# A change to a kernel

A Trainium2 kernel in raw Bass. Each change is traced through the code before it is run; then its result is given, and at the end why.

## The inputs

From the reference program:

~~~python
D_MODEL = 1024
BATCH = 1
SEQ = 256
DEPTH = 2
DEC_BATCH = 8
DEC_SEQ = 8
PAST_LEN = 1024
PAGE_SIZE = 128
N_EVEN = (DEPTH + 1) // 2
N_ODD = DEPTH // 2
D_A = D_MODEL // 2
DH_A = 64
H_A = D_A // DH_A
R_DECAY = 64
R_ICLR = 64
R_GATE = 128
A_PROJ = 3 * D_A + R_DECAY + R_ICLR + R_GATE
GN_EPS = 64e-5
D_B = D_MODEL // 2
H_B = 4
C_B = D_B // H_B
CHUNK = 128
D_C = D_MODEL // 2
H_C = 8
DH_C = D_C // H_C
CONV_W = 4
LRU_C = 8.0
D_D = D_MODEL // 2
H_D = 8
DH_D = D_D // H_D
DILATED = ((128, 1), (512, 4), (2048, 16))
WINDOW_MAX = 2048
ATT_BLOCK = 128
N_BUCKETS = 32
BUCKET_MAX_DIST = WINDOW_MAX
NEG_BIG = -1e30
N_GROUPS = 4
EXP_PER_GROUP = 4
N_EXPERTS = N_GROUPS * EXP_PER_GROUP
TOP_K_INNER = 2
D_EXPERT = 512
NORM_EPS = 1e-6
kernel_name = 'hybrid_rwkv7_gmlp_rglru_dilated_hmoe_step'
~~~

The reference program's inputs, by name, type and shape:

~~~text
x_prompt: float32 [1, 256, 1024]
x_sample: float32 [8, 8, 1024]
state_wkv: float32 [1, 8, 8, 64, 64]
state_shift: float32 [1, 8, 1792]
state_conv: float32 [1, 8, 3, 512]
state_rglru: float32 [1, 8, 512]
cache_k: float32 [1, 8, 1024, 8, 64]
cache_v: float32 [1, 8, 1024, 8, 64]
norm_mix: float32 [2, 1024]
norm_ffn: float32 [2, 1024]
norm_final: float32 [1024]
w_in_even: float32 [1, 1024, 2816]
w_out_even: float32 [1, 1024, 1024]
shift_mu: float32 [1, 1792]
decay_w0: float32 [1, 512]
decay_up: float32 [1, 64, 512]
iclr_a0: float32 [1, 512]
iclr_up: float32 [1, 64, 512]
gate_up: float32 [1, 128, 512]
key_k: float32 [1, 512]
key_a: float32 [1, 512]
bonus_r_k: float32 [1, 8, 64]
lnx_g: float32 [1, 512]
lnx_b: float32 [1, 512]
sgu_norm_g: float32 [1, 512]
sgu_norm_b: float32 [1, 512]
sgu_w: float32 [1, 4, 128, 128]
sgu_b: float32 [1, 4, 128]
w_in_odd: float32 [1, 1024, 2560]
w_out_odd: float32 [1, 1024, 1024]
conv_w: float32 [1, 4, 512]
conv_b: float32 [1, 512]
rgate_w: float32 [1, 8, 64, 64]
rgate_b: float32 [1, 512]
igate_w: float32 [1, 8, 64, 64]
igate_b: float32 [1, 512]
lru_lambda: float32 [1, 512]
rel_bias: float32 [32, 8]
router_group_w: float32 [2, 1024, 4]
router_group_b: float32 [2, 4]
router_expert_w: float32 [2, 1024, 16]
router_expert_b: float32 [2, 16]
exp_w_gate: float32 [2, 16, 1024, 512]
exp_w_up: float32 [2, 16, 1024, 512]
exp_w_down: float32 [2, 16, 512, 1024]
~~~

## The kernel

This version passes the check below. Parts that the changes do not touch are left out, as marked.

~~~python
from collections import namedtuple
from contextlib import ExitStack
import concourse.bass as bass
from concourse import mybir
F32 = mybir.dt.float32
F32R = mybir.dt.float32r
ALU = mybir.AluOpType
ACT = mybir.ActivationFunctionType
AX = mybir.AxisListType.X
P = 128
D = 1024
KT = D // P
# ... lines 13 to 18 left out
NE = 16
# ... lines 20 to 28 left out
MOE_CHUNKS = NE * EXPERT_CHUNKS
# ... lines 30 to 34 left out
AT_IN1 = AT_MOE0 + MOE_CHUNKS
AT_OUT1 = AT_IN1 + IN1_CHUNKS
AT_MOE1 = AT_OUT1 + OUT_CHUNKS
STREAM = AT_MOE1 + MOE_CHUNKS
# ... lines 39 to 50 left out
    at, out = 0, {}
# ... lines 52 to 83 left out
    return max(at for at in PHASES if at <= c)
# ... lines 85 to 101 left out
def decoder_layers(nc, ins, outs, stop=None):
    with ExitStack() as ctx:
# ... lines 104 to 106 left out
        def S(name):
            if name not in made:
                made[name] = ctx.enter_context(nc.semaphore(name))
            return made[name]
# ... lines 111 to 119 left out
        small = sb("small", [P, 380])
# ... lines 121 to 139 left out
        y_parts = overlay("y_parts", 20096, [P, 2, D], F32R)
        ps = ctx.enter_context(nc.psum_tensor("ps", [P, 8, 512], F32))
# ... lines 142 to 163 left out
        lt = small[:, 0:60].rearrange("p (a b) -> p a b", a=3)
        ra = small[:, 60:120].rearrange("p (a b) -> p a b", a=3)
        rb = small[:, 120:180].rearrange("p (a b) -> p a b", a=3)
        rc = small[:, 180:240].rearrange("p (a b) -> p a b", a=3)
        rs = small[:, 288:324].rearrange("p (a b) -> p a b", a=12)
        eps_norm = small[:, 324:325]
        eps_gn = small[:, 325:326]
# ... lines 171 to 185 left out
        def heads_of(at, n=64, low=False):
            v = w_space[:, at:at + 8 * n] if low else arena[:, at:at + 8 * n]
            return v.rearrange("p (s t) -> p s t", s=8)
        def work_set(at, low=False):
# ... lines 190 to 204 left out
        w_end = small[:, 330:378].rearrange("p (a b) -> p a b", a=HT)
# ... lines 206 to 208 left out
        roots, rinv = small[:, 60:87], small[:, 87:114]
        gn_root, gn_rinv = small[:, 114:138], small[:, 138:162]
        mu_left, key_left, zero = small[:, 162:176], small[:, 176:180], small[:, 326:327]
        gates_rstd = state_flat[:, 192:243].rearrange("p (a b) -> p a b", a=3)
        gates_tok, rstd_tok = gates_rstd[:, :, 0:16], gates_rstd[:, :, 16:17]
        sums_sq = state_flat[:, 243:249].rearrange("p (h a) -> p h a", h=2)
        rms_base, rms_root = state_flat[:, 249:252], state_flat[:, 252:255]
# ... lines 216 to 250 left out
        def tile_product(eng, bank, slot, m, x_hi, x_lo, follow=False):
# ... lines 252 to 261 left out
        def norm_act(eng, i, split, ready=None, between=None):
# ... lines 263 to 271 left out
        def norm_root(eng, i):
            eng.wait_ge(S("norm_ms"), i + 1)
            eng.activation(s_root, ps[:, 2 if i == 2 else 0, 0:T], ACT.Sqrt, bias=eps_norm, scale=1.0 / D).then_inc(S("norm_root"), 1)
# ... lines 275 to 305 left out
        def dense_products(eng, at):
# ... lines 307 to 326 left out
            def down(c, e, it=None):
                eng.wait_ge(S("hid_lo_made"), e + 1 + (0 if it is None else it))
                for half in range(2):
                    chunk_ready(c + half, it)
                    for m in range(HT):
                        if half and (e + 1) % NE:
                            eng.wait_ge(S("down_added"), 2 * HT * e + m + 1 + (0 if it is None else 2 * HT * it))
                        elif half:
                            eng.wait_ge(S("final_added"), KT * (e // NE) + m + 1)
                        mm = half_product(eng, 4 + m, W_RING + (c - at + half) % 2, m, hid_hi, hid_lo, 0, True, True)
                        mm.then_inc(S("tile_done"), 1)
            return gate, up, down
# ... lines 339 to 379 left out
        def moe_pe(eng, layer, at, rest=lambda begun: None):
# ... lines 381 to 406 left out
        def dense_pe(eng, layer, at):
            ni, e0 = 1 + 2 * layer, NE * layer
            gate, up, down = dense_products(eng, at)
# ... lines 410 to 426 left out
            with eng.Fori(0, NE - 1) as it:
                gate(at + 4, e0 + 1, it)
                down(at + 6, e0, it)
                up(at + 8, e0 + 1, it)
            down(at + MOE_CHUNKS - 2, e0 + NE - 1)
            if layer:
                eng.wait_ge(S("final_added"), 2 * KT)
                for n in range(2):
                    for i in range(3):
                        turn_rows(eng, i, n, True).then_inc(S("rows_done"), 1)
            for name, n in (("turned_route", 4), ("gathered", 8), ("hid_turned", NE), ("moved", 32)):
                eng.sem_inc(S(name), n)
        def moe_act(eng, layer, at):
            first, second = HALF_BANKS[layer]
            if layer:
                tensor_did(eng, "s_out3")
                eng.activation(small[:, 327:328], eps_norm, ACT.Sqrt)
# ... lines 444 to 448 left out
            def squared(n):
                a, b = TOKEN_TILES[n % 3]
                eng.wait_ge(S("x_turned"), 6 * layer + n + 1)
                eng.activation(tok_lo[n // 3][0:b - a, n % 3, :], ps[0:b - a, first[n % 3], :], ACT.Square, accum_out=sums_sq[0:b - a, n // 3, n % 3:n % 3 + 1])\
                   .then_inc(S("squared"), 1)
# ... lines 454 to 457 left out
            for n in range(3):
                squared(n)
# ... lines 460 to 468 left out
            for n in range(3, 6):
                squared(n)
            eng.wait_ge(S("rms_base"), layer + 1)
            for i, (a, b) in enumerate(TOKEN_TILES):
                eng.wait_ge(S("squared"), 6 * layer + 4 + i)
                eng.activation(rms_root[0:b - a, i:i + 1], sums_sq[0:b - a, 1, i:i + 1], ACT.Sqrt, bias=rms_base[0:b - a, i:i + 1], scale=1.0 / D)\
# ... lines 475 to 487 left out
        def dense_split_hi(eng, at, c, it=None):
# ... lines 489 to 492 left out
        def dense_split_lo(eng, at, c, it=None):
# ... lines 494 to 533 left out
        def front_dve(eng, layer, at, i):
# ... lines 535 to 540 left out
            elif i == HT + 1:
                for n in range(3):
                    token_low(eng, layer, n)
                eng.wait_ge(S("squared"), 6 * layer + 3)
                eng.tensor_scalar(rms_base, sums_sq[:, 0, :], 1.0 / D, 1e-6, ALU.mult, ALU.add).then_inc(S("rms_base"), 1)
# ... lines 546 to 553 left out
        def moe_dve(eng, layer, at):
# ... lines 555 to 562 left out
            next_reads(eng, eng.reciprocal(rstd_tok, rms_root.unsqueeze(2)))
            raw_tok, bias = ps[:, second[0], 0:60].rearrange("p (a b) -> p a b", a=3), ps[:, second[0], 64:84]
            eng.tensor_tensor(lt[:, 0:2, :], raw_tok[:, 0:2, :], rstd_tok[:, 0:2, :].broadcast_to((P, 2, 20)), ALU.mult)
            next_reads(eng, eng.tensor_tensor(lt[0:64, 2, :], raw_tok[0:64, 2, :], rstd_tok[0:64, 2, :].broadcast_to((64, 20)), ALU.mult))
# ... lines 567 to 633 left out
        def dense_dve(eng, layer, at):
# ... lines 635 to 652 left out
            def add_down(e, it=None, c=None):
                done = "down_added" if it is not None else "final_added"
                for m in range(2 * HT):
                    more = 0 if it is None else 2 * HT * it
                    eng.wait_ge(S("tile_done"), tile(at + MOE_CHUNKS - 2 if it is None else at + 6, m) + (0 if it is None else EXPERT_TILES * it))
# ... lines 658 to 690 left out
        flag = small[:, 378:379].bitcast(mybir.dt.int32)
        tok_hi = overlay("tok_hi", 0, [P, 3, D], F32R)
# ... lines 693 to 710 left out
        LAST_DOWN = AT_MOE0 + MOE_CHUNKS - 1
# ... lines 712 to 719 left out
        final_w, y_rows = overlay("final_w", 0, [P, D], F32)[:, :], overlay("y_rows", D, [P, 3, D], F32)[:, :, :]
        def turn_rows(eng, i, n, stop=False):
            a, b = TOKEN_TILES[i]
            for k in range(HT):
                mm = eng.matmul(ps[0:b - a, FINAL_BANK[i][n], P * k:P * k + P], xt[:, HT * n + k, a:b], ident, start=(k == 0),
                                stop=(stop and k == HT - 1), skip_group_check=True)
            return mm
        def expert_chunk(at, e):
            return at + (EXPERT_CHUNKS * e - 2 if e else 0)
        def sorted_pe(eng, layer, at):
# ... lines 730 to 752 left out
            def down(c, e, between=None, halves=(0, 1), at_k={}):
                hh, hl = hid_parts(layer, e)
                eng.wait_ge(S("hid_lo_made"), e0 + e + 1)
                for n in halves:
                    if e % 4 == 0 and 4 * layer + e // 4:
                        eng.wait_ge(S("y_kept"), 2 * (4 * layer + e // 4 - 1) + n + 1)
                    if c + n == LAST_DOWN:
                        eng.wait_ge(S("last_parts"), 2)
                    else:
                        eng.wait_ge(S("w_lo_made"), c + n + 1)
                    hi, lo = (v(W_SLOT[c + n]).rearrange("p (k n) -> p k n", k=4) for v in (hi_slot, lo_slot))
                    out = ps[:, DOWN_BANK + n, :]
                    for k in range(HT):
                        if (n, k) in at_k:
                            at_k[n, k]()
                        if c + n == LAST_DOWN and k == 2:
                            eng.wait_ge(S("w_lo_made"), AT_IN1 + 1)
                        eng.matmul(out, hh[:, k, :], hi[:, k, :], start=(e % 4 == 0 and k == 0), stop=False)
                        eng.matmul(out, hh[:, k, :], lo[:, k, :], start=False, stop=False)
                        mm = eng.matmul(out, hl[:, k, :], hi[:, k, :], start=False, stop=(e % 4 == 3 and k == HT - 1))
                    mm.then_inc(S("tile_done"), 4)
                    if n == 0 and between is not None:
                        between()
            def gather():
                def part(k, i):
                    a, b = TOKEN_TILES[i]
                    cols = slice(P * k, P * k + P)
                    eng.matmul(ps[:, k, :], tok_hi[0:b - a, i, cols], select_r[0:b - a, i, :], start=(i == 0), stop=False)
                    mm = eng.matmul(ps[:, k, :], tok_lo[k // HT][0:b - a, i, P * (k % HT):P * (k % HT) + P], select_r[0:b - a, i, :], start=False, stop=(i == 2))
                    if i == 2:
                        mm.then_inc(S("gathered"), 1)
                eng.wait_ge(S("tok_low"), 6 * layer + 6)
                for i in range(3):
                    eng.wait_ge(S("select_made"), 3 * layer + i + 1)
                    for k in range(HT):
                        part(k, i)
                for k in range(HT, KT):
                    for i in range(3):
                        part(k, i)
            def scatter(q, ks):
                for k in ks:
                    eng.wait_ge(S("y_kept"), 2 * (4 * layer + q) + k // 4 + 1)
                    if k >= 3 and q == 3:
                        eng.wait_ge(S("final_added"), KT * layer + k - 2)
                    elif k >= 3:
                        eng.wait_ge(S("down_added"), 2 * HT * e0 + 32 * q + 4 * (k - 2))
                    out = ps[:, MOVE_BANK + k % 3, 0:T]
                    eng.matmul(out, y_hi[:, P * k:P * k + P], slot_rows[q], start=True, stop=False)
                    eng.matmul(out, y_lo[:, P * k:P * k + P], slot_rows[q], start=False, stop=True).then_inc(S("moved"), 1)
            def place_rows(g):
                bank = ROUTE_BANK[g]
                eng.wait_ge(S("x_lo_made"), KT * layer + bank + 1)
                eng.wait_ge(S("gates_tok"), layer + 1)
                for i, (a, b) in enumerate(TOKEN_TILES):
                    eng.transpose(ps[:, bank, a:b], select[0:b - a, i, g, :], ident[0:b - a, 0:b - a])
                for i, (a, b) in enumerate(TOKEN_TILES):
                    mm = eng.matmul(ps[:, bank, T:PG], select[0:b - a, i, g, :], gates_rstd[0:b - a, i, :], start=(i == 0), stop=(i == 2))
                mm.then_inc(S("turned_route"), 1)
            gather()
            place_rows(0)
            for e in range(NE):
                q, i = e // 4, e % 4
                c = expert_chunk(at, e)
                if e0 + e:
                    eng.wait_ge(S("silu_made"), HT * (e0 + e))
                product(c, q, GATE_BANK, (lambda: turn(e - 1)) if e else None)
                late = layer == 0 and e == NE - 1
                if e:
                    down(c + 2, e - 1, halves=(0,) if late else (0, 1))
                if e0 + e:
                    eng.wait_ge(S("hid_made"), e0 + e)
                if e == 0:
                    eng.wait_ge(S("route_kept"), 4 * layer + 1)
                product(c + (4 if e else 2), q, UP_BANK, (lambda: place_rows(e + 1)) if e < 3 else None)
                if q and i < 3:
                    scatter(q - 1, SCATTERED[i + 1])
            if layer == 0:
                down(at + MOE_CHUNKS - 6, NE - 2, halves=(1,), at_k={(1, 2): lambda: turn(NE - 1)})
                def scatter_first():
                    eng.wait_ge(S("down_added"), 2 * HT * e0 + 96)
                    scatter(3, range(3))
                down(at + MOE_CHUNKS - 2, NE - 1, at_k={(1, 3): scatter_first})
                scatter(3, range(3, 6))
                eng.wait_ge(S("w_lo_made"), AT_IN1 + 1)
                for k in range(KT):
                    first_tiles(eng, k)
                    if k < 2:
                        scatter(3, (6 + k,))
            else:
                eng.wait_ge(S("down_added"), 2 * HT * e0 + 96)
                for i, n in ((0, 0), (0, 1), (1, 0)):
                    turn_rows(eng, i, n)
# ... lines 845 to 858 stand in the diff
            e0 = NE * layer
            def hid_split(e):
                eng.wait_ge(S("hid_turned"), e0 + e + 1)
                eng.activation(hid_parts(layer, e)[0], ps[:, TURN_BANK, :].rearrange("p (k n) -> p k n", k=HT), ACT.Copy).then_inc(S("hid_hi_made"), 1)
            def y_keep(q, half):
                c = expert_chunk(at, 4 * q + 4) + 2 if q < 3 else at + MOE_CHUNKS - 2
                eng.wait_ge(S("tile_done"), tiles_through(c + half))
                if q and half == 0:
                    eng.wait_ge(S("moved"), 32 * layer + 8 * q)
                eng.activation(y_hi[:, 512 * half:512 * half + 512], ps[:, DOWN_BANK + half, :], ACT.Copy).then_inc(S("y_hi_kept"), 1)
            def gathered_hi(k):
                eng.wait_ge(S("gathered"), KT * layer + k + 1)
                eng.activation(x_hi[k], ps[:, k, :], ACT.Identity, bias=zero, scale=par(f"norm_ffn{layer}", k)).then_inc(S("x_hi_made"), 1)
            def route_kept(g):
                eng.wait_ge(S("turned_route"), 4 * layer + g + 1)
                eng.activation(slot_rows[g], ps[:, ROUTE_BANK[g], 0:T], ACT.Copy)
                eng.activation(slot_gates[:, g, :], ps[:, ROUTE_BANK[g], T:PG], ACT.Copy).then_inc(S("route_kept"), 1)
            split_hi(eng, at + 2)
            group_exp(eng, layer)
            for k in range(4):
                gathered_hi(k)
            pair_exp(eng, layer)
            for k in range(4, KT):
                gathered_hi(k)
            route_kept(0)
            split_hi(eng, at + 3)
            for e in range(NE):
                q, i = e // 4, e % 4
                c = expert_chunk(at, e)
                if e:
                    hid_split(e - 1)
                last = at + MOE_CHUNKS
                todo = [n for n in range(c + 4, c + (10 if e else 8)) if n < last]
                if layer == 0 and e == NE - 1:
                    todo[3] = AT_IN1
                for n in todo[0:1]:
                    split_hi(eng, n)
                eng.wait_ge(S("tile_done"), tiles_through(c + 1))
                if i == 0:
                    eng.wait_ge(S("route_kept"), 4 * layer + q + 1)
                eng.activation(h_tok_hid, ps[:, GATE_BANK, :], ACT.Silu, scale=slot_gates[:, q, NE:NE + 1]).then_inc(S("silu_made"), HT)
                for n in todo[1:3]:
                    split_hi(eng, n)
                if q and i == 0:
                    y_keep(q - 1, 0)
                    y_keep(q - 1, 1)
                for n in todo[3:4]:
                    split_hi(eng, n)
                for n in todo[4:]:
                    split_hi(eng, n)
                if e < 3:
# ... lines 910 to 916 stand in the diff
                hi, raw_ = hi_slot(W_SLOT[LAST_DOWN]), raw_chunk(LAST_DOWN)
                eng.wait_ge(S(f"raw_loaded{RAW_SLOT[LAST_DOWN]}"), 16 * RAW_LOADS[LAST_DOWN])
                eng.wait_ge(S("tile_done"), tiles_through(LAST_DOWN - 2))
                eng.activation(last_half(hi, 0), last_half(raw_, 0), ACT.Copy).then_inc(S("last_parts"), 1)
                eng.activation(last_half(hi, 1), last_half(raw_, 1), ACT.Copy).then_inc(S("w_hi_made"), 1)
                y_keep(3, 0)
                mix1_raw_hi(eng, 0)
                y_keep(3, 1)
                for k in range(1, KT):
                    mix1_raw_hi(eng, k)
            for name, n in (("norm_sq", 4), ("norm_root", 1), ("norm_hi", 2), ("gates_ch", 1), ("gate_rows", NE)):
                eng.sem_inc(S(name), n)
        def sorted_dve(eng, layer, at):
            e0 = NE * layer
            def hid_split(e):
                eng.wait_ge(S("hid_hi_made"), e0 + e + 1)
                hi, lo = hid_parts(layer, e)
                eng.tensor_tensor(lo, ps[:, TURN_BANK, :].rearrange("p (k n) -> p k n", k=HT), hi, ALU.subtract).then_inc(S("hid_lo_made"), 1)
            def add(q, ks):
                for k in ks:
                    eng.wait_ge(S("moved"), 32 * layer + 8 * q + k + 1)
                    mm = eng.tensor_tensor(xt[:, k, :], xt[:, k, :], ps[:, MOVE_BANK + k % 3, 0:T], ALU.add)
                    if q < 3:
                        mm.then_inc(S("down_added"), 4)
                    else:
                        mm.then_inc(S("final_added"), 1)
            def y_keep_lo(q, half):
                eng.wait_ge(S("y_hi_kept"), 2 * (4 * layer + q) + half + 1)
                cols = slice(512 * half, 512 * half + 512)
                eng.tensor_tensor(y_lo[:, cols], ps[:, DOWN_BANK + half, :], y_hi[:, cols], ALU.subtract).then_inc(S("y_kept"), 1)
            def gathered_lo(k):
                eng.wait_ge(S("x_hi_made"), KT * layer + k + 1)
                eng.scalar_tensor_tensor(x_lo[k], ps[:, k, :], par(f"norm_ffn{layer}", k), x_hi[k], ALU.mult, ALU.subtract).then_inc(S("x_lo_made"), 1)
            eng.sem_inc(S("gated"), NE)
            expert_choice(eng, layer)
            for k in range(4):
                gathered_lo(k)
            expert_gates(eng, layer)
            eng.tensor_tensor(gates_tok, gates_tok, rstd_tok.broadcast_to((P, 3, 16)), ALU.mult).then_inc(S("gates_tok"), 1)
            for k in range(4, KT):
                gathered_lo(k)
            split_lo(eng, at + 2)
            split_lo(eng, at + 3)
            for e in range(NE):
                q, i = e // 4, e % 4
                c = expert_chunk(at, e)
                if e:
                    hid_split(e - 1)
                if q:
                    add(q - 1, SCATTERED[i])
                last = at + MOE_CHUNKS
                todo = [n for n in range(c + 4, c + (10 if e else 8)) if n < last]
                if layer == 0 and e == NE - 1:
                    todo[3:4] = []
                ahead = 5 if e else 2
                for n in todo[0:ahead][0:3]:
                    split_lo(eng, n)
                if q and i == 0:
                    y_keep_lo(q - 1, 0)
                    y_keep_lo(q - 1, 1)
                for n in todo[3:ahead]:
                    split_lo(eng, n)
                if e == NE - 1 and layer == 0:
                    eng.wait_ge(S("w_hi_made"), AT_IN1)
                    eng.tensor_tensor(lo_slot(W_SLOT[AT_IN1]), raw_chunk(AT_IN1), hi_slot(W_SLOT[AT_IN1]), ALU.subtract).then_inc(S("w_lo_made"), 1)
                if i == 0:
                    eng.wait_ge(S("route_kept"), 4 * layer + q + 1)
                eng.wait_ge(S("silu_made"), HT * (e0 + e + 1))
                eng.wait_ge(S("tile_done"), tiles_through(c + (3 if e == 0 else 4 if layer == 0 and e == NE - 1 else 5)))
                eng.scalar_tensor_tensor(h_tok_hid, h_tok_hid, slot_gates[:, q, e:e + 1], ps[:, UP_BANK, :], ALU.mult, ALU.mult).then_inc(S("hid_made"), 1)
                for n in todo[ahead:]:
                    split_lo(eng, n)
            hid_split(NE - 1)
            if layer == 0:
                hi, lo, raw_ = hi_slot(W_SLOT[LAST_DOWN]), lo_slot(W_SLOT[LAST_DOWN]), raw_chunk(LAST_DOWN)
                eng.wait_ge(S("last_parts"), 1)
                eng.tensor_tensor(last_half(lo, 0), last_half(raw_, 0), last_half(hi, 0), ALU.subtract).then_inc(S("last_parts"), 1)
                eng.wait_ge(S("w_hi_made"), AT_IN1 + 1)
                eng.tensor_tensor(last_half(lo, 1), last_half(raw_, 1), last_half(hi, 1), ALU.subtract).then_inc(S("w_lo_made"), 1)
                y_keep_lo(3, 0)
                add(3, range(3))
                mix1_raw_lo(eng, 0)
                y_keep_lo(3, 1)
                for k in range(3, KT):
                    add(3, (k,))
                    mix1_raw_lo(eng, k - 2)
                for k in range(KT - 2, KT):
                    mix1_raw_lo(eng, k)
            else:
                y_keep_lo(3, 0)
                y_keep_lo(3, 1)
                eng.sem_inc(S("final_added"), KT)
            eng.sem_inc(S("down_added"), 32)
            for name, n in (("norm_rstd", 1), ("norm_h", KT), ("norm_lo", 2)):
                eng.sem_inc(S(name), n)
        sq_left = [overlay(f"sq_left{n}", 6144 - LOW + 512 * n, [P, 512], F32)[:, :] for n in range(6)]
        def final_rows(n):
            a, b = TOKEN_TILES[n % 3]
            return b - a, ps[0:b - a, FINAL_BANK[n % 3][n // 3], :], y_rows[0:b - a, n % 3, 512 * (n // 3):512 * (n // 3) + 512]
        def final_act(eng):
            def root(i):
                m = final_rows(i)[0]
                eng.wait_ge(S("rms_base"), 3)
# ... lines 1020 to 1051 stand in the diff
                if i % 2 == 0:
                    eng.wait_ge(S("w_lo_made"), c + 1)
                if i >= 8:
                    eng.wait_ge(S(f"{n}_taken"), i - 7)
                mm = tile_product(eng, i % 8, W_SLOT[c], i % 2, h_hi, h_lo)
                mm.then_inc(S("tile_done"), 1)
        def out_proj_act(eng, at, done=0):
            for c in range(done, OUT_CHUNKS):
                split_hi(eng, at + c)
        def out_proj_dve(eng, n, at, done=0):
            for c in range(done, 2):
                split_lo(eng, at + c)
            for i in range(KT):
                eng.wait_ge(S("tile_done"), tile(at, i))
                eng.tensor_tensor(xt[:, i, :], xt[:, i, :], ps[:, i, 0:T], ALU.add).then_inc(S(f"{n}_taken"), 1)
                if i in (1, 3):
                    split_lo(eng, at + 2 + i // 2)
                front_dve(eng, 1, AT_MOE1, i)
        R_T, K_T, V_T = xs[:, 0:4, :], xs[:, 4:8, :], xs[:, 8:12, :]
        flat = lambda v: v.rearrange("p a b -> p (a b)")
        def prompt_sample(v, lead=0):
            return v[:, 0:TP], v[:, TP:T].rearrange("p (b s) -> p b s", b=NB)
        IN0_BANK = [n % 4 for n in range(2 * IN0_CHUNKS)]
        MIXED = [sum(i < A_TILES for i in IN0_ORDER[:n + 1]) for n in range(2 * IN0_CHUNKS)]
        K_MIXED, R_MIXED, V_MIXED = 6, 10, 14
        SPANS = ((0, 0), (P, 0), (T - P, 64))
        def mix0_act(eng):
            eng.wait_ge(S("constants_set"), 2)
            for q in range(4):
                eng.wait_ge(S(f"x_loaded{q // 2}"), 16)
                eng.activation(squares(0)[:, 2 * q:2 * q + 2, :], xt[:, 2 * q:2 * q + 2, :], ACT.Square).then_inc(S("norm_sq"), 1)
            split_hi(eng, AT_IN0)
            norm_root(eng, 0)
            split_hi(eng, AT_IN0 + 1)
            norm_split_hi(eng, 0)
            eng.wait_ge(S("small_loaded"), 16 * 7)
            eng.wait_ge(S("mix0_vector"), MIX0_VECTOR["left_made"])
            def lora_in():
                eng.wait_ge(S("shift_mixed"), 1)
                eng.activation(xs[0:64, 12, :], xs[0:64, 12, :], ACT.Tanh).then_inc(S("lora_in"), 1)
            def gate_in():
                eng.wait_ge(S("shift_mixed"), 2)
                eng.activation(xs[:, 13, :], xs[:, 13, :], ACT.Sigmoid).then_inc(S("lora_in"), 1)
            def sgu_squares():
                eng.wait_ge(S("mix0_vector"), MIX0_VECTOR["sgu_centred"])
                eng.activation(sq_gv, gv, ACT.Square).then_inc(S("sgu_sq"), 1)
            def decay():
                for j in range(HT):
                    eng.wait_ge(S("lora_done"), j + 1)
                    eng.activation(s1[:, j, :], ps[:, 4 + j, 0:T], ACT.Sigmoid, bias=par("decay_w0", j)).then_inc(S("decay_sig"), 1)
            def iclr():
                for j in range(HT):
                    eng.wait_ge(S("lora_done"), HT + j + 1)
                    eng.activation(s4[:, j, :], ps[:, 4 + j, 0:T], ACT.Sigmoid, bias=par("iclr_a0", j)).then_inc(S("iclr_made"), 1)
            def key_squares():
                for j in range(HT):
                    eng.wait_ge(S("shift_mixed"), K_MIXED - HT + j + 1)
                    eng.activation(s6[:, j, :], K_T[:, j, :], ACT.Square, scale=par("key_k", j)).then_inc(S("kk_sq"), 1)
            def key_factor():
                eng.wait_ge(S("iclr_made"), HT)
                for j in range(HT):
                    eng.activation(s5[:, j, :], s4[:, j, :], ACT.Identity, bias=key_left[:, j:j + 1], scale=par("key_a", j)).then_inc(S("key_factor"), 1)
            def roots_made():
                eng.wait_ge(S("mix0_vector"), MIX0_VECTOR["roots_in"])
                eng.activation(roots, roots, ACT.Sqrt).then_inc(S("roots_made"), 1)
            def decays(i):
                eng.wait_ge(S("mix0_vector"), MIX0_VECTOR["log_prev"])
                to, src, scale = ((s3, s2, -0.6065306597126334), (s1, s1, -0.6065306597126334), (s2, s2, 0.6065306597126334))[i]
                eng.activation(to, src, ACT.Exp, scale=scale).then_inc(S("decays_made"), 1)
            def vn_shifted():
                eng.wait_ge(S("mix0_vector"), MIX0_VECTOR["vn_scaled"])
                for j in range(HT):
                    eng.activation(gv[:, j, :], gv[:, j, :], ACT.Identity, bias=par("sgu_b", j)).then_inc(S("vn_made"), 1)
            def vn_rows():
                for i in range(3):
                    eng.wait_ge(S("vn_turned"), i + 1)
                    n = P if i < 2 else TS
                    eng.activation(vn_tok[0:n, i, :], ps[0:n, 5 + i, :], ACT.Copy).then_inc(S("vn_tok_made"), 1)
            def bonus_kept():
                eng.wait_ge(S("mix0_vector"), MIX0_VECTOR["reads_made"])
# ... lines 1132 to 1173 left out
            eng.activation(gn_root, ps[:, 0, 0:24], ACT.Sqrt, bias=eps_gn, scale=1.0 / 64).then_inc(S("gn_root"), 1)
# ... lines 1175 to 1177 left out
        def mix0_dve(eng):
            eng.memset(small[:, 0:60], 0.0).then_inc(S("constants_set"), 1)
            eng.memset(zero, 0.0)
            eng.memset(eps_norm, 1e-6)
# ... lines 1182 to 1472 left out
        def half(bank, par, n=64):
# ... lines 1474 to 1493 left out
        def wkv_pe(eng):
# ... lines 1495 to 1516 left out
            def turn_rows(bank, high, low):
                for j in range(HT):
                    eng.transpose(ps[:, bank, P * j:P * j + P], high[:, j, T - P:T], ident)
                for j in range(HT):
                    mm = eng.transpose(ps[0:TS, bank, P * j:P * j + P], low[:, j, TP:T], ident)
                mm.then_inc(S("wkv_product2"), 1)
# ... lines 1523 to 1672 left out
            turn_rows(7, V_T, V_T)
# ... lines 1674 to 1693 left out
            turn_rows(5, K_T, s4)
# ... lines 1695 to 1993 left out
        def mix1_act(eng):
            eng.activation(small[:, 327:328], eps_norm, ACT.Sqrt)
# ... lines 1996 to 2093 left out
            eng.activation(lru_m, lru_m, ACT.Sqrt, scale=0.25).then_inc(S("mix1_scalar"), 1)
# ... lines 2095 to 2543 left out
                out1_rows(eng, i, (0, 1, 2, 3), False, True).then_inc(S("tile_done"), 1)
            for i in range(HT, KT):
                out1_rows(eng, i, range(KT), True, True).then_inc(S("tile_done"), 1)
                front_pe(eng, 1, i)
        def out1_rows(eng, i, ks, start, stop):
            c = AT_OUT1 + i // 2
            if i == 2 and not stop:
                vector_did(eng, "out_lo")
            else:
                eng.wait_ge(S("w_lo_made"), c + 1)
            hi, lo = (v(W_SLOT[c]).rearrange("p (m k n) -> p m k n", m=2, k=KT) for v in (hi_slot, lo_slot))
            out = ps[:, i, 0:T]
            for k in ks:
                y_hi_, y_lo_ = (attn_hi[:, k - HT, :], attn_lo[:, k - HT, :]) if k >= HT else (h_hi[:, k, :], h_lo[:, k, :])
                eng.matmul(out, hi[:, i % 2, k, :], y_hi_, start=(start and k == ks[0]), stop=False)
                eng.matmul(out, hi[:, i % 2, k, :], y_lo_, start=False, stop=False)
                mm = eng.matmul(out, lo[:, i % 2, k, :], y_hi_, start=False, stop=(stop and k == ks[-1]))
            return mm
        def mix1_pool(eng):
            eng.wait_ge(S("bias_loaded"), 64)
            eng.wait_ge(S("norm_lo"), 6)
            for h in range(8):
                eng.tensor_tensor(bias_p[:, h, :], bias_p[:, h, :], count_p, ALU.add)
            eng.tensor_tensor(bias_s, bias_s, count_s, ALU.add).then_inc(S("biases_made"), 1)
        @block.sync
        def _(eng):
            for q in range(2):
                eng.dma_start(xt[:, 4 * q:4 * q + 4, :], ins["x"][:, 4 * q:4 * q + 4, :]).then_inc(S(f"x_loaded{q}"), 16)
            eng.dma_start(consts[:, 0:2 * P], ins["consts"][:, 0:2 * P]).then_inc(S("norm_loaded"), 16)
            eng.dma_start(params[:, :], ins["params"]).then_inc(S("norm_loaded"), 16)
            for c in range(2):
                load_chunk(eng, c)
            for to, name in ((router[:, :, :, :], "router"), (shift0, "shift0"), (lora, "lora"), (sw, "sgu_w"), (sw8, "sgu_w8")):
                eng.dma_start(to, ins[name]).then_inc(S("small_loaded"), 16)
            eng.dma_start(consts[:, 2 * P:NCONST], ins["consts"][:, 2 * P:NCONST]).then_inc(S("small_loaded"), 16)
            eng.dma_start(sbias, ins["sgu_bias"].broadcast_to((P, HT, T))).then_inc(S("small_loaded"), 16)
            for c in range(2, RAW_RING):
                load_chunk(eng, c)
            eng.dma_start(swkv, ins["wkv0"]).then_inc(S("wkv0_loaded"), 16)
            for c in range(RAW_RING, AT_MOE0 + RAW_RING):
                load_chunk(eng, c)
            eng.wait_ge(S("out0_taken"), 1)
            eng.wait_ge(S("states_stored"), 32)
            for c in range(AT_MOE0 + RAW_RING, AT_IN1 + RAW_RING):
                load_chunk(eng, c)
            eng.wait_ge(S("tile_done"), tiles_through(AT_IN1 - 1))
            eng.wait_ge(S("w_lo_made"), AT_IN1 + 1)
            for to, name in ((lru_w, "lru_gates"), (conv0, "conv0"), (lru0, "lru0")):
                eng.dma_start(to, ins[name]).then_inc(S("lru_loaded"), 16)
            for to, name in ((bias_p, "bias_prompt"), (bias_s, "bias_sample")):
                eng.dma_start(to, ins[name]).then_inc(S("bias_loaded"), 16)
            for n in KV_LOADS[0:4]:
                load_kv(eng, n)
            for to, name in ((count_p, "count_prompt"), (count_s, "count_sample")):
                eng.dma_start(to, ins[name]).then_inc(S("bias_loaded"), 16)
            load_chunk(eng, AT_IN1 + RAW_RING)
            for n in KV_LOADS[4:6]:
                load_kv(eng, n)
            for c in range(AT_IN1 + RAW_RING + 1, AT_IN1 + 9):
                load_chunk(eng, c)
            for n in KV_LOADS[6:10]:
                load_kv(eng, n)
            load_chunk(eng, AT_IN1 + 9)
            for n in KV_LOADS[10:14]:
                load_kv(eng, n)
            load_chunk(eng, AT_OUT1 + 2)
            for n in KV_LOADS[14:18]:
                load_kv(eng, n)
            load_chunk(eng, AT_OUT1)
            for n in KV_LOADS[18:26]:
                load_kv(eng, n)
            load_chunk(eng, AT_OUT1 + 1)
            for n in KV_LOADS[26:]:
                load_kv(eng, n)
            for c in range(AT_OUT1 + RAW_RING, AT_MOE1 + RAW_RING):
                load_chunk(eng, c)
            eng.wait_ge(S("out1_taken"), 1)
            for c in range(AT_MOE1 + RAW_RING, STREAM):
                load_chunk(eng, c)
            for name, n in (("gathered", 2 * KT), ("route_kept", 8), ("gated", 2 * NE)):
                eng.wait_ge(S(name), n)
            eng.dma_start(final_w, ins["final_w"].broadcast_to((P, D))).then_inc(S("final_w_loaded"), 16)
            for i, (a, b) in enumerate(TOKEN_TILES):
                eng.wait_ge(S("y_scaled"), i + 1)
                eng.wait_ge(S("y_second"), i + 1)
                eng.dma_start(outs["y"][0:b - a, i, :], y_rows[0:b - a, i, :]).then_inc(S("y_stored"), 16)
            eng.wait_ge(S("y_stored"), 48)
        @block.scalar
        def _(eng):
            mix0_act(eng)
            out_proj_act(eng, AT_OUT0, 2)
            moe_act(eng, 0, AT_MOE0)
            mix1_act(eng)
            out_proj_act(eng, AT_OUT1, 2)
            moe_act(eng, 1, AT_MOE1)
            final_act(eng)
        @block.vector
        def _(eng):
            mix0_dve(eng)
            moe_dve(eng, 0, AT_MOE0)
            mix1_dve(eng)
            out_proj_dve(eng, "out1", AT_OUT1, 2)
            moe_dve(eng, 1, AT_MOE1)
            final_dve(eng)
        @block.tensor
        def _(eng):
            mix0_pe(eng)
            def second_layer(begun):
                mix1_pe(eng, begun)
                moe_pe(eng, 1, AT_MOE1)
            moe_pe(eng, 0, AT_MOE0, second_layer)
        @block.gpsimd
        def _(eng):
            eng.memset(hid_hi[:, 0, :].bitcast(F32), 1.0).then_inc(S("warm_set"), 1)
            eng.wait_ge(S("norm_loaded"), 32)
            eng.wait_ge(S("small_loaded"), 16 * 7)
            rows, at = router[:, :, :, :].rearrange("p l k n -> p (l k) n"), PCOL["norm_ffn0"][0]
            eng.tensor_tensor(rows, rows, params[:, at:at + 2 * KT].unsqueeze(2).broadcast_to((P, 2 * KT, 20)), ALU.mult).then_inc(S("router_scaled"), 1)
            eng.wait_ge(S("vn_made"), HT)
            eng.dma_start(outs["chunk_v"], gv[:, :, TP:T]).then_inc(S("chunk_v_stored"), 16)
            eng.wait_ge(S("in0_taken"), IN0_ORDER.index(A_TILES - 3) + 1)
            eng.dma_start(outs["shift"], shift_out).then_inc(S("shift_stored"), 16)
            eng.wait_ge(S("state_made"), 5)
            eng.dma_start(outs["wkv_p"], state[:, :, :]).then_inc(S("states_stored"), 16)
            eng.wait_ge(S("sample_state"), HT)
            eng.wait_ge(S("states_stored"), 16)
            eng.dma_start(outs["wkv_s"], swkv).then_inc(S("states_stored"), 16)
            mix1_pool(eng)
            eng.wait_ge(S("in1_taken"), V_DONE)
            eng.dma_start(outs["value"], v1).then_inc(S("value_stored"), 16)
            eng.dma_start(outs["key"], k1).then_inc(S("rows_stored"), 16)
            eng.wait_ge(S("mix1_vector"), MIX1_VECTOR["xc_made"])
            eng.dma_start(outs["conv"], conv_out).then_inc(S("rows_stored"), 16)
            eng.wait_ge(S("mix1_vector"), MIX1_VECTOR["lru_kept"])
            eng.dma_start(outs["lru"], lru_out).then_inc(S("rows_stored"), 16)
            eng.wait_ge(S("rows_stored"), 48)
            for name, n in (("value_stored", 16), ("chunk_v_stored", 16), ("shift_stored", 16), ("states_stored", 32)):
                eng.wait_ge(S(name), n)
def lay_consts():
    import numpy as np
    c = np.zeros((P, NCONST), np.float32)
    def put(name, a):
        at, n = CCOL[name]
        c[:a.shape[0], at:at + n] = a
    i, j = np.arange(64)[:, None], np.arange(64)[None, :]
    twice = lambda a: np.concatenate([a, a], 0).astype(np.float32)
    block = lambda n: (i // n) == (j // n)
    put("ident", np.eye(P))
    put("ones", np.ones((P, P)))
    put("head_ones", np.kron(np.eye(2), np.ones((64, 64))))
    t = np.arange(T)
    starts = np.where(t < TP, t % C == 0, (t - TP) % NS == 0)
    put("reset", np.broadcast_to(1.0 - starts, (P, T)))
    put("mask_prompt", twice(np.concatenate([i < j, i <= j], 1)))
    put("mask_sample", twice(np.concatenate([(i < j) & block(8), (i <= j) & block(8)], 1)))
    put("diag8", twice((i < j) & block(8)))
    put("low8", twice((i > j) & block(8)))
    put("low16", twice((i > j) & block(16) & ~block(8)))
    put("low32", twice((i > j) & block(32) & ~block(16)))
    put("low64", twice((i > j) & ~block(32)))
    put("eye64", twice(i == j))
    put("own_batch", twice(np.arange(TS)[:, None] // NS == np.arange(NB)[None]))
    ii, jj = np.arange(P)[:, None], np.arange(P)[None]
    put("tri", (ii <= jj).astype(np.float32))
    put("first", np.broadcast_to(np.concatenate([4.0 - np.arange(4), 16.0 - np.arange(16)]), (P, 20)))
    r = np.arange(P)
    same = ((r // 64)[:, None] == np.arange(16)[None] // 8) & ((r % 8)[:, None] == np.arange(16)[None] % 8)
    put("same_query", np.concatenate([same & ((r // 32) % 2 == jp)[:, None] for jp in range(2)], 1))
# ... lines 2712 to 2723 left out
def lay_out(inputs):
# ... lines 2725 to 2729 left out
    x = np.concatenate([g["x_prompt"].reshape(TP, D), g["x_sample"].reshape(TS, D)], 0)
# ... lines 2731 to 2736 left out
    place(AT_IN0, g["w_in_even"][0].reshape(D, 2 * IN0_CHUNKS, P)[:, list(IN0_ORDER)].reshape(D, -1), 2)
    place(AT_OUT0, g["w_out_even"][0], 2)
    place(AT_IN1, g["w_in_odd"][0].reshape(D, 2 * IN1_CHUNKS, P)[:, list(IN1_ORDER)].reshape(D, -1), 2)
    place(AT_OUT1, g["w_out_odd"][0], 2)
    for layer, at in enumerate((AT_MOE0, AT_MOE1)):
        for e in range(NE):
# ... lines 2743 to 2746 left out
            d = at + MOE_CHUNKS - 2 if e == NE - 1 else at + EXPERT_CHUNKS * (e + 1)
# ... lines 2748 to 2753 left out
        at, n = PCOL[name]
# ... lines 2755 to 2768 left out
    a["final_w"] = g["norm_final"].reshape(1, D)
# ... lines 2770 to 2804 left out
OUTS = {"y": (P, 3, D), "shift": (P, A_TILES, 9), "wkv_p": (P, HT, 64), "wkv_s": (P, HT, NB, 64), "chunk_v": (P, HT, TS),
        "conv": (P, HT, 27), "lru": (P, HT, 9), "key": (P, HT, T), "value": (P, HT, T)}
def gather(o):
    rows = lambda v: v.transpose(2, 1, 0).reshape(v.shape[2], -1)
    y = o["y"].transpose(1, 0, 2).reshape(3 * P, D)[:T]
# ... lines 2810 to 2814 left out
    return (y[None, :TP], y[TP:].reshape(NB, NS, D), wkv_p, shift[None, :1], conv[None, None, :3], lru[None, :1],
# ... lines 2816 to 2829 left out
~~~

## The check

Each version is built for the chip and then run in the instruction-level simulator with its race detector on. The run must end, and the outputs must be finite and agree with the reference within bounds. A version can fail by a data race, a semaphore race, a deadlock, NaN or inf, wrong values, a read of memory that it has not written, or a refusal by the build. The simulator fills memory that was never written with NaN and refuses most reads of bytes that still belong to an earlier tile.

## Change 1, to the kernel above

~~~diff
--- before.py
+++ after.py
@@ -845,14 +845,15 @@
                 turn(NE - 1)
                 for i, n in ((1, 1), (2, 0)):
                     turn_rows(eng, i, n)
-                down(at + MOE_CHUNKS - 2, NE - 1, lambda: turn_rows(eng, 2, 1))
-                for n in range(2):
+                def last_rows(n):
                     eng.wait_ge(S("y_kept"), 2 * (4 * layer + 3) + n + 1)
                     cols = slice(512 * n, 512 * n + 512)
                     for i, (a, b) in enumerate(TOKEN_TILES):
                         out = ps[0:b - a, FINAL_BANK[i][n], :]
                         eng.matmul(out, slot_rows[3][:, a:b], y_hi[:, cols], start=False, stop=False, skip_group_check=True)
                         eng.matmul(out, slot_rows[3][:, a:b], y_lo[:, cols], start=False, stop=True, skip_group_check=True).then_inc(S("rows_done"), 1)
+                down(at + MOE_CHUNKS - 2, NE - 1, lambda: turn_rows(eng, 2, 1), at_k={(1, 3): lambda: last_rows(0)})
+                last_rows(1)
             for name, n in (("norm_ms", 1), ("gates_back", 1), ("gate_bc", NE)):
                 eng.sem_inc(S(name), n)
         def sorted_act(eng, layer, at):
@@ -910,7 +911,6 @@
                     route_kept(e + 1)
             hid_split(NE - 1)
             if layer:
-                eng.activation(small[:, 327:328], eps_norm, ACT.Sqrt)
                 y_keep(3, 0)
                 y_keep(3, 1)
             else:
@@ -1020,32 +1020,43 @@
                 eng.wait_ge(S("squared"), 16 + i)
                 eng.activation(rms_root[0:m, i:i + 1], sums_sq[0:m, 1, i:i + 1], ACT.Sqrt, bias=rms_base[0:m, i:i + 1], scale=1.0 / D)\
                    .then_inc(S("rms_root"), 1)
+            eng.activation(small[:, 327:328], eps_norm, ACT.Sqrt)
             for n in range(6):
                 m, row, _ = final_rows(n)
                 eng.wait_ge(S("rows_done"), n + 1)
                 eng.activation(sq_left[n][0:m, :], row, ACT.Square, accum_out=sums_sq[0:m, n // 3, n % 3:n % 3 + 1]).then_inc(S("squared"), 1)
-            for i in range(3):
-                root(i)
-            for i in range(3):
+                if n > 2:
+                    root(n - 3)
+            for i in range(2):
                 m, _, out = final_rows(3 + i)
                 eng.wait_ge(S("final_weighted"), 4 + i)
                 eng.wait_ge(S("final_rstd"), i + 1)
                 eng.activation(out, out, ACT.Identity, bias=zero[0:m, :], scale=rstd_tok[0:m, i, :]).then_inc(S("y_second"), 1)
         def final_dve(eng):
             eng.wait_ge(S("final_w_loaded"), 16)
-            for n in range(6):
+            def weighted(n):
                 m, row, out = final_rows(n)
-                eng.wait_ge(S("squared"), 13 + n)
+                eng.wait_ge(S("rows_done"), n + 1)
                 eng.tensor_tensor(out, row, final_w[0:m, 512 * (n // 3):512 * (n // 3) + 512], ALU.mult).then_inc(S("final_weighted"), 1)
-                if n == 2:
-                    eng.tensor_scalar(rms_base, sums_sq[:, 0, :], 1.0 / D, 1e-6, ALU.mult, ALU.add).then_inc(S("rms_base"), 1)
-            for i in range(3):
+            def scaled_first(i):
                 m, _, out = final_rows(i)
                 eng.wait_ge(S("rms_root"), 7 + i)
                 eng.reciprocal(rstd_tok[0:m, i, :], rms_root[0:m, i:i + 1]).then_inc(S("final_rstd"), 1)
                 eng.wait_ge(S("final_rstd"), i + 1)
                 eng.wait_ge(S("final_weighted"), i + 1)
                 eng.tensor_scalar(out, out, rstd_tok[0:m, i, :], None, ALU.mult).then_inc(S("y_scaled"), 1)
+            for n in range(3):
+                weighted(n)
+            eng.wait_ge(S("squared"), 15)
+            eng.tensor_scalar(rms_base, sums_sq[:, 0, :], 1.0 / D, 1e-6, ALU.mult, ALU.add).then_inc(S("rms_base"), 1)
+            weighted(3)
+            scaled_first(0)
+            weighted(4)
+            scaled_first(1)
+            scaled_first(2)
+            m, row, out = final_rows(5)
+            eng.wait_ge(S("rows_done"), 6)
+            eng.scalar_tensor_tensor(out, row, rstd_tok[0:m, 2, :], final_w[0:m, 512:1024], ALU.mult, ALU.mult).then_inc(S("y_second"), 1)
         def project_pe(eng, n, at, chunks):
             for i in range(2 * chunks):
                 c = at + i // 2
~~~

### Trace

1. Hunks, in order.
   - PE, layer 1 tail: the last `down` gains `at_k={(1, 3): last_rows(0)}`, and `last_rows(1)` follows. It touches `y_kept`, `FINAL_BANK`, `DOWN_BANK`, `y_hi`, `y_lo`, `slot_rows[3]`, `rows_done`.
   - `sorted_act`: the Sqrt into `small[:, 327:328]` is removed.
   - `final_act`: that Sqrt is added. `root(n - 3)` moves into the square loop. The `y_second` loop shrinks from 3 trips to 2.
   - `final_dve`: `weighted` waits on `rows_done` instead of `squared`. The steps are reordered. Tile 2's second half becomes one `scalar_tensor_tensor` that increments `y_second`.

2. Can `last_rows(0)` deadlock inside `down`? Layer 1 waits for `y_kept` >= 2*(4+3)+0+1 = 15. Half 0 of `down` ends in `mm.then_inc(S("tile_done"), 4)` before half 1 begins. ACT's `y_keep(3, 0)` waits for `tiles_through(c + 0)` and `moved` >= 32+24 = 56, the latter from scatters issued earlier by PE. It gives `y_hi_kept` = 15. DVE's `y_keep_lo(3, 0)` waits for exactly that and gives `y_kept` = 15. Nothing in this chain needs half 1. `last_rows(1)` waits for 16, which needs half 1's `tile_done`, and that increment is issued before it. There is no cycle.

3. Are the accumulations sound? The `turn_rows` calls are (0,0), (0,1), (1,0), then (1,1), (2,0), then (2,1) between the halves. All six banks are therefore started before k == 3 of half 1. `last_rows(0)` uses start=False on `FINAL_BANK[i][0]`. Half 1 accumulates in `DOWN_BANK + 1`. The bank tables are left out. The old code already wrote `FINAL_BANK[2][1]` between halves while ACT and DVE read `DOWN_BANK`, and five final banks were live throughout `down`, so overlap with the down banks would already have destroyed sums. While `last_rows(0)` reads `y_hi` columns 0:512, only columns 512:1024 remain to be written, by `y_keep(3, 1)`. PE increments `rows_done` in the order (0,0), (1,0), (2,0), (0,1), (1,1), (2,1), matching `final_rows(n)`.

4. `rows_done` = 1 now arrives while `down` still has k = 3 of half 1 to run. Does the earlier write of `y_rows` meet a PE operand? `y_rows` is overlay D to 4D, and `sq_left` lies at 6144 - LOW and above. Placement of `hid_parts`, the weight slots, `y_hi` and `slot_rows` is in omitted lines. This stays open and carries no finding. For ACT, the squares still follow `y_keep(3, 1)` in its own program, and that waits for the end of half 1. The DVE writes follow `y_keep_lo(3, 1)` in DVE's program, and that waits for `y_hi_kept` 16 from `y_keep(3, 1)`.

5. The moved Sqrt writes column 327 from `eps_norm`, set long before. No printed line reads column 327, and its writers are ACT instructions. Both the sorted and dense paths reach `final_act`, so nothing is lost.

6. ACT loop values: 12 `squared` increments come from the two layers. n = 0, 1, 2 give 13, 14, 15. n = 3 gives 16, then `root(0)` waits for `rms_base` >= 3 and `squared` >= 16. n = 5 gives 18 and `root(2)` waits for 18. DVE does `weighted(0..2)` on `rows_done` 1..3, waits for `squared` 15, and then writes `rms_base`, giving 3. That needs nothing from n = 3. DVE reads `sums_sq[:, 0, :]` (columns 243:246) while ACT may write half 1 (246:249), so the bytes are disjoint.

7. DVE values: `weighted(3)` gives `final_weighted` 4. `scaled_first(0)` needs `rms_root` 7, which is `root(0)` after square 3. `weighted(4)` gives 5, then `scaled_first(1)` and `(2)` need 8 and 9. ACT's two second-half scales need `final_weighted` 4, 5 and `final_rstd` 1, 2, all reached. No wait is unreachable.

8. Is the new operand set legal? `scalar_tensor_tensor` has one PSUM tensor, one SBUF tensor and a [64, 1] scalar, all starting at partition 0. `scaled_first(2)` already waits for `final_rstd` 3, which completes the reciprocal before the scalar is read. The instruction is sound in itself.

9. What did `squared` >= 13+n protect? Square n on ACT and `weighted(n)` on DVE read the same `FINAL_BANK`. Both are now released by `rows_done` >= n+1 and nothing orders them. The Trainium skill's PSUM page says ScalarE and VectorE reading one bank and quadrant at once collide, reads against reads included. For n = 0, DVE can start its multiply as ACT starts its square. This is a real hazard on the chip. Whether the simulator's detector counts two reads is not shown. Tile 2's second half is safe, because `rms_root` 9 follows Square 5.

10. Who increments `y_second` now? ACT does for i = 0 and i = 1, and DVE does for tile 2. Sync waits for `y_second` >= i+1 before storing tile i. Is DVE's increment ordered after both of ACT's? DVE's last waits are `rms_root` 9 (`root(2)`, issued by ACT before either scale), `final_rstd` 3, `final_weighted` 3 and `rows_done` 6. None of them comes from ACT's scale instructions.

11. Following it: after `root(2)`, ACT runs two 512-column Identities, and DVE runs a reciprocal, a `tensor_scalar` and the fused multiply. If DVE finishes before ACT's second Identity, ACT's first plus DVE's make 2. Sync's wait for 2 is then met while `y_rows[:, 1, 512:1024]` is still being written. In the extreme order, DVE's increment alone meets the wait for 1. `y_scaled` >= i+1 covers only the DVE first halves. So different increments can meet one wait, and the store behind it can read unfinished bytes. The old loop had all three increments on ACT, in FIFO order.

12. Weighing: there is no deadlock, and the arithmetic is equivalent. Two faults remain: the shared reads of a PSUM bank (earlier in time, detection uncertain) and the two-engine `y_second` count (a structural ambiguity with no ordering edge, with a possible DMA data race behind it). The semaphore race is the firmer ground, so the forecast is a report of it on `y_second`.

Verdict before the run: it fails with a semaphore race (chance of passing: 12 in 100).

### Result

The version failed with a data race.

~~~text
PsumBankConflict: PSUM bank conflict (core 0): DVE READ(ps) and the earlier Activation READ(ps) both use PSUM bank 5, partitions 0-31, and nothing orders them: the earlier instruction is Activation instruction #583 and engine DVE is only synchronized with Activation instructions through #581.
Prior Instruction I-2306 : ACT Activation wait:S[rows_done]>=1 out=[dt.float32@sq_left0_76_set:[[512, 128], [1, 512]], dt.float32@state_set+243:[[256, 128], [1, 1]]] in=[dt.float32@ps_set+2560:[[4096, 128], [1, 512]], 0, 1, 0] func=ActivationFunctionType.Square  update:S[squared]++1
Current Instruction I-4562 : DVE TensorTensor wait:S[rows_done]>=1 out=[dt.float32@y_rows_75_set:[[3072, 128], [1, 512]]] in=[dt.float32@ps_set+2560:[[4096, 128], [1, 512]], dt.float32@final_w_74_set:[[1024, 128], [1, 512]]] op=AluOpType.mult  update:S[final_weighted]++1
~~~

## Trying a fix

Step 9 found it: Activation Square and DVE TensorTensor both start on `rows_done` >= 1 and read bank 5; DVE is synchronized only through #581, not #583. `weighted(n)` needs `squared` >= 13+n again. Steps 10 and 11 name the second slip, `y_second`, mended by a DVE wait for 2.

~~~diff
--- before.py
+++ after.py
@@ -1037,5 +1037,5 @@
             def weighted(n):
                 m, row, out = final_rows(n)
-                eng.wait_ge(S("rows_done"), n + 1)
+                eng.wait_ge(S("squared"), 13 + n)
                 eng.tensor_tensor(out, row, final_w[0:m, 512 * (n // 3):512 * (n // 3) + 512], ALU.mult).then_inc(S("final_weighted"), 1)
             def scaled_first(i):
@@ -1057,4 +1057,5 @@
             m, row, out = final_rows(5)
             eng.wait_ge(S("rows_done"), 6)
+            eng.wait_ge(S("y_second"), 2)
             eng.scalar_tensor_tensor(out, row, rstd_tok[0:m, 2, :], final_w[0:m, 512:1024], ALU.mult, ALU.mult).then_inc(S("y_second"), 1)
         def project_pe(eng, n, at, chunks):
~~~

Each `weighted(n)` now follows its Square. `rms_root` 9 orders the fused read. ACT needs only `final_weighted` 5 and `final_rstd` 2 to reach `y_second` 2, both given before the new wait, so no cycle. DVE's increment then follows both counted ones. The remaining risk is the left-out bank tables and overlays under `last_rows(0)`, likely sound. Chance of passing: 88 in 100.

The patched version passed the check.

The pass confirms that the two waits suffice for the check; the patched version was not run on a chip. The `squared` wait cures the bank fault but gives up the early start of `weighted(n)`. The `y_second` wait, not tested alone, keeps the fused multiply from overlapping ACT's two Identities; a separate semaphore for DVE's increment would avoid that. That `last_rows(0)` is "likely sound" was a guess at left-out tables.

## Why change 1 failed

The rule is in the Trainium skill's PSUM page: two engines must not access one bank and quadrant at once, reads against reads included. Colliding reads return wrong data and the run ends with status 1004, so a chip is exposed whenever the reads overlap (not run). Before the change, `eng.wait_ge(S("squared"), 13 + n)` protected each pair: two layers give twelve increments, so 13 needs Square 0's completion.

The trace in hindsight. Step 9 found the exact pair and the rule, then left it at "Whether the simulator's detector counts two reads is not shown". The PSUM page names reads against reads as a collision. The check does not name PSUM bank conflicts, but an unordered pair that the page calls a hardware error was enough to rank first.

Step 12 went wrong by calling the `y_second` count "the firmer ground", although step 9's pair comes earlier in the program and equally has no edge. Both readers of that pair hang on one wait, which orders neither after the other.

The second fault, in steps 10 and 11, is supported by the code, but no run reported it. In the patched version DVE waits for `y_second` >= 2 before the fused multiply, so its increment comes after both of ACT's.

Step 4 stayed open over operand placement, and the message does not touch it. With or without the restored `squared` wait, DVE's first multiply follows `y_keep_lo(3, 1)` and through it `y_keep(3, 1)`, which waits for the end of half 1.

To carry over. When a change replaces a wait on another reader's completion with a wait on the producer, check whether two engines now read one PSUM bank and quadrant unordered. On trn2 two engines that do so at the same time collide, even when both only read.
